# A change to a kernel

A Trainium2 kernel in raw Bass. Each change is traced through the code before it is run; then its result is given, and at the end why.

## The inputs

From the reference program:

~~~python
D_MODEL = 1024
BATCH = 1
SEQ = 256
DEPTH = 1
ATT_HEADS = 8
HEAD_DIM = 64
ATT_WIDTH = ATT_HEADS * HEAD_DIM
CONV_GROUPS = 8
CONV_WIDTH = D_MODEL - ATT_WIDTH
CONV_K = 3
FFN_CONV_K = 3
D_FF = 2816
Q_BLOCK = 128
RMS_EPS = 1e-6
IN_COLS = 3 * ATT_WIDTH + 3 * CONV_WIDTH + 2 * D_MODEL
IN_SPLITS = (ATT_WIDTH, 2 * ATT_WIDTH, 3 * ATT_WIDTH,
             3 * ATT_WIDTH + CONV_WIDTH, 3 * ATT_WIDTH + 2 * CONV_WIDTH,
             3 * ATT_WIDTH + 3 * CONV_WIDTH, 3 * ATT_WIDTH + 3 * CONV_WIDTH + D_MODEL)
GDN_HEADS = 8
GDN_DK = 128
GDN_DV = 128
GDN_CONV = 4
GDN_CHUNK = 64
FOX_HEADS = 8
FOX_DH = 128
FOX_BLOCK = 128
D_FF_2 = 4 * D_MODEL
EPS = 1e-6
GDN_QK_W = GDN_HEADS * GDN_DK
GDN_V_W = GDN_HEADS * GDN_DV
FOX_W = FOX_HEADS * FOX_DH
IN_SPLITS_2 = (GDN_QK_W, GDN_QK_W, GDN_V_W, GDN_V_W, GDN_HEADS, GDN_HEADS,
             FOX_W, FOX_W, FOX_W, FOX_HEADS, D_MODEL, D_MODEL)
N_IN = sum(IN_SPLITS_2)
_drawn_inputs = setup_inputs
def setup_inputs(seed=0):
    out = dict(first_inputs(seed))
    for name, value in second_inputs(seed + 1).items():
        if name != "x":
            out[name + "_2"] = value
    return out
def setup_inputs(seed=0):
    import zlib
    import numpy as np
    out = dict(_drawn_inputs(seed))
    spreads = {}
    factors = {'norm_mix_g_2': 7.848,
     'gdn_norm_g_2': 8.0,
     'fox_q_norm_g_2': 21.394,
     'fox_k_norm_g_2': 8.0,
     'norm_mlp_g_2': 16.811}
    for name, (base, spread) in spreads.items():
        noise = np.random.default_rng([zlib.crc32(name.encode()), seed]).standard_normal(out[name].shape)
        drawn = base * np.exp(spread * noise) if base else spread * noise
        out[name] = __import__('jax').numpy.asarray(drawn.astype(out[name].dtype))
    for name, factor in factors.items():
        out[name] = (out[name] * factor).astype(out[name].dtype)
    return out
~~~

## The kernel

This version passes the check below. Parts that the changes do not touch are left out, as marked.

~~~python
from contextlib import ExitStack
import concourse.bass as bass
from concourse import mybir
F32 = mybir.dt.float32
F32R = mybir.dt.float32r
ALU = mybir.AluOpType
ACT = mybir.ActivationFunctionType
AX = mybir.AxisListType.X
P = 128
T = 256
D = 1024
DC = D // P
# ... lines 13 to 19 left out
NRAW = 3
# ... lines 21 to 32 left out
        self.sem, self.names = sem, names
# ... lines 34 to 38 left out
    def add(self, work):
        self.now.append(work)
# ... lines 41 to 46 left out
class Ticks:
    def __init__(self):
        self.now = 0
    def to(self, n):
        assert n >= self.now
        for _ in range(n - self.now):
            yield
        self.now = n
def squares_at(r):
    return 9 + r + max(r - 4, 0)
def head_at(h):
    return 21 + h + h // 2
BLOCKS_OUT, BLOCKS_IN, INVERT, INVERSES_OUT, INVERSES_IN, START_Y = 33, 40, 47, 55, 59, 65
# ... lines 60 to 68 stand in the diff
def two_blocks(nc, x, norm_mix_pre, w_in, conv_mix_w, w_att_branch, w_conv_branch, w_out, norm_mix_post,
               norm_ffn_pre, w_up, conv_ffn_w, w_down, norm_ffn_post, norm_mix_g_2, w_in_2, gdn_conv_w_2,
               gdn_a_log_2, gdn_dt_bias_2, gdn_norm_g_2, fox_q_norm_g_2, fox_k_norm_g_2, fox_f_bias_2,
               w_proj_gdn_2, w_proj_fox_2, w_out_2, norm_mlp_g_2, w_up_2, w_down_2, out):
    ctx = ExitStack()
    with ctx:
        base = 16640
        off = {"p": 0}
        def at(name, shape, o, dt=F32):
# ... lines 78 to 85 left out
        def sem(name):
            return ctx.enter_context(nc.semaphore(name))
        def steps(name, *names):
            return Steps(sem(name), *names)
# ... lines 90 to 98 left out
        XH = fixed("xh", [P, 8, T], F32R)
        XL = fixed("xl", [P, 8, T], F32R)
# ... lines 101 to 104 left out
        ident = fixed("ident", [P, P])
# ... lines 106 to 114 left out
        M16 = fixed("m16", [P, P])
# ... lines 116 to 118 left out
        CG = {"mix": 0, "ffn": 8, "mix2": 16, "mlp2": 24, "cmix": 32, "gn": 44, "fq": 45, "fk": 46,
# ... lines 120 to 122 left out
        def reg(name, shape, kb, dt=F32, place=0):
            return at(name, shape, R0 + kb * KB + place, dt)
# ... lines 125 to 168 left out
        sums = nc.dram_tensor("sums", [2, NH, T], F32)
# ... lines 170 to 178 left out
        Yt = reg("Yt", [P, 2, 8, P], 32)
        Tm = reg("Tm", [P, 2, 8, P], 40)
        U16 = reg("U16", [P, 16, 16], 48)
# ... lines 182 to 189 stand in the diff
        oSv = FG[:].rearrange("p a (h d) -> p a h d", h=8)
        oaH = reg("oaH", [P, 8, T], 24, F32R, place=MOVES)
        oaL = reg("oaL", [P, 8, T], 32, F32R, place=MOVES)
# ... lines 193 to 198 left out
        PS = [ctx.enter_context(nc.psum_tensor(f"ps{i}", [P, 512], F32)) for i in range(8)]
# ... lines 200 to 207 left out
        def mid(ap, n):
            return ap.unsqueeze(1).broadcast_to([ap.shape[0], n, ap.shape[1]])
        def last(ap, n):
            return ap.unsqueeze(2).broadcast_to([ap.shape[0], ap.shape[1], n])
        def e_of(r):
            hs = slice(4 * (r % 2), 4 * (r % 2) + 4)
            return E1[:, hs, :] if r >= 2 else E0[:, hs, 0:P]
        def sq_of(r):
            return Tm[:, r % 4 // 2, 4 * (r % 2):4 * (r % 2) + 4, :]
# ... lines 217 to 230 left out
        cst = steps("constants", "id0", "id", "np", "on", "tri0", "tri", "uf0", "uf", "ui0", "ui1", "ui", *(f"uv{k}" for k in range(6)),
# ... lines 232 to 270 left out
        spe = steps("small_pe", "proj", "turn", "cum", "gs")
# ... lines 272 to 294 left out
        gns = steps("gdn_squared", "s")
        gnr = steps("gdn_summed", "r")
        gnd = steps("gdn_scale", "e", "i", "D")
# ... lines 298 to 312 stand in the diff
        onA = steps("o_sq", "sq")
        onD = steps("o_dve", "red", "s2", "os", "sc")
        onP = steps("o_pow", "fa")
# ... lines 316 to 341 left out
        def unit_of(src, r0, kc, c0, mode, free=None, k0=0, first=True):
# ... lines 343 to 440 left out
        def sync(e):
            xv = x[0].rearrange("(a p) n -> p a n", p=P)
            chunks = "a (c p) -> (a c) p"
            def weights(u):
                src, s = units[u][0], u % NRAW
# ... lines 446 to 448 left out
                e.dma_start(tile_of(RAW, u), src).then_inc(raw[s], 16)
# ... lines 450 to 455 left out
            for dst, src in ((R1[8:16, :], norm_ffn_pre.rearrange(chunks, p=P)),
# ... lines 457 to 462 left out
                e.dma_start(dst, src).then_inc(ld_rows, 16)
# ... lines 464 to 487 left out
        def gpsimd(e):
# ... lines 489 to 549 left out
            def low(u):
                k, kc = halves_of(u)[1]
                H, L, R = (tile_of(t, u)[:, k:kc, :] for t in (WH, WL, RAW))
                e.wait_ge(*hi("half", 2 * u + 1))
                in_turn()
                signals(e.tensor_tensor(L, R, H.bitcast(F32), ALU.subtract), lop)
# ... lines 556 to 558 left out
            def unit(u, at=None, begins=None):
                if u + AHEAD in POOL_HALF:
                    soon.add(later(lambda: low(u + AHEAD), 4))
                for t in range(1, ticks(u) + 1):
                    if t == at:
                        begins()
                    soon.tick()
                    side.tick()
# ... lines 567 to 689 left out
        def vector(e):
            soon, side = Side(), Side()
            def low(u, h):
                k, kc = halves_of(u)[h]
                H, L, R = (tile_of(t, u)[:, k:kc, :] for t in (WH, WL, RAW))
                e.wait_ge(*hi("half", 2 * u + h))
                e.tensor_tensor(L, R, H.bitcast(F32), ALU.subtract).then_inc(lo.sem)
# ... lines 697 to 703 left out
            def unit(u, at=None, begins=None):
                if u == 0:
                    soon.add(later(lambda: (low(1, 0), low(1, 1)), 1))
                if u + AHEAD < NU:
                    soon.add(lows(u + AHEAD))
                for t in range(1, ticks(u) + 1):
                    if t == at:
                        begins()
                    soon.tick()
                    side.tick()
# ... lines 714 to 719 left out
            def copy(o, i):
                return e.tensor_copy(o, i)
# ... lines 722 to 730 left out
            def x_low(n, gcol, c):
                b = 3 + c // 2
                e.wait_ge(*xth("hi", 8 * turn_of(n) + (c | 1)))
                e.scalar_tensor_tensor(XL[:, c, :], PS[b][:, (c % 2) * 256:(c % 2 + 1) * 256], COLS[:, gcol + c:gcol + c + 1],
                                       XH[:, c, :].bitcast(F32), ALU.mult, ALU.subtract).then_inc(xtl.sem)
# ... lines 736 to 738 left out
            def post(p, u, i, a):
# ... lines 740 to 745 left out
                e.tensor_tensor(FG[:, a, sl], ps, GP[:, sl], ALU.mult).then_inc(pfg.sem)
# ... lines 747 to 750 left out
            def x2_scaled(a):
                e.wait_ge(*nrs("pow", 4 + a))
                e.wait_ge(ld_gn, 16)
                for k in (0, 512):
                    e.scalar_tensor_tensor(XS[:, a, k:k + 512], XRES[:, a, k:k + 512], rs[:, 2 + a:3 + a], GN[:, k:k + 512],
                                           ALU.mult, ALU.mult).then_inc(nsc.sem)
            def x2_low(a, h):
                e.wait_ge(*x2h("hi", 2 * a + h))
                e.tensor_tensor(x2_part(XL, a, h), x2_ps(a, h), x2_part(XH, a, h).bitcast(F32), ALU.subtract).then_inc(x2l.sem)
            def rest_of_cols():
                yield from pause(17)
                e.wait_ge(*gn("rest"))
                copy(COLS[:, 8:275], PS[7][:, 8:275]).then_inc(cols.sem)
# ... lines 764 to 799 left out
            def up_conv(v):
                i = v // 2
                ps, dst, cbase = main_ps(U_UP + v), (ya, yg)[v % 2][i % 2], (CG["cfa"], CG["cfg"])[v % 2]
                for j in range(2):
                    for d in (1, 2):
                        c = cbase + FC1 * (2 - d) + 2 * i + j
                        e.wait_ge(*(fca("y1", v) if d == 1 else fcd(f"y1{j}", v)))
                        mac(dst[:, j, d:T], ps[:, j * 256:j * 256 + T - d], COLS[:, c:c + 1], dst[:, j, d:T]).then_inc(fcd.sem)
# ... lines 808 to 817 left out
            def small():
# ... lines 819 to 821 left out
                copy(gst[:], ps[0:24, 0:256]).then_inc(sdv.sem)
                yield from pause(6)
                e.wait_ge(*spe("turn"))
                copy(gsm[:], ps[:, 256:304].rearrange("p (a n) -> p a n", a=2)).then_inc(sdv.sem)
# ... lines 826 to 829 left out
                e.tensor_tensor(G_g, gsm[:, :, 0:8], mid(hb[:, 0, :], 2), ALU.add).then_inc(sdv.sem)
                e.wait_ge(*sac("ln1"))
                e.tensor_scalar(G_G, G_g, 1.0, 0.0, ALU.mult, ALU.max).then_inc(sdv.sem)
# ... lines 833 to 835 left out
                e.tensor_scalar(hb[:, 1, :], hb[:, 1, :], -1.0, None, ALU.mult).then_inc(sdv.sem)
                e.wait_ge(*sdv("na"))
                e.tensor_tensor(G_g, G_G, mid(hb[:, 1, :], 2), ALU.mult).then_inc(sdv.sem)
                e.wait_ge(*sac("ln2"))
                e.tensor_scalar(tmp3, gsm[:, :, 8:16], -1.0, 0.0, ALU.mult, ALU.max).then_inc(sdv.sem)
                e.wait_ge(*sdv("mx2"))
                e.tensor_tensor(tmp3, tmp3, tmp2, ALU.add).then_inc(sdv.sem)
                e.tensor_tensor(gsm[:, :, 16:24], gsm[:, :, 16:24], mid(hb[:, 2, :], 2), ALU.add).then_inc(sdv.sem)
                e.wait_ge(*sac("ln3"))
                e.tensor_scalar(G_gl, gsm[:, :, 16:24], -1.0, 0.0, ALU.mult, ALU.max).then_inc(sdv.sem)
# ... lines 846 to 848 left out
                e.tensor_scalar(G_lf, G_gl, -1.0, None, ALU.mult).then_inc(sdv.sem)
                yield from pause(6)
                e.wait_ge(*spe("cum"))
                copy(CX[:, 1, :], PS[4][0:NH, 256:512]).then_inc(sdv.sem)
                e.tensor_scalar(CX[:, 0, :], PS[4][0:NH, 0:256], -1.0, None, ALU.mult).then_inc(sdv.sem)
                yield from pause(3)
                e.wait_ge(*spe("gs"))
                copy(gv_[:, 2:5].rearrange("p n a h -> p (n a h)"), PS[5][:, 0:48]).then_inc(sdv.sem)
# ... lines 857 to 869 left out
            def fox_norm(n):
# ... lines 871 to 881 left out
                e.tensor_tensor(heads4(v), heads4(v), last(root, P), ALU.mult).then_inc(fnd.sem)
# ... lines 883 to 910 left out
            def gdn_conv(v):
                ps = main_ps(U_GK + v)
                c0 = CG["gdn"] + 8 * (1, 0, 2)[v // 4] + 2 * (v % 4)
                for j in range(2):
                    for d in (1, 2, 3):
                        c = c0 + j + 24 * (3 - d)
                        dst = half_of(v // 4, slice(d, T), 2 * (v % 4) + j)
                        e.wait_ge(*(gca("y1", v) if d == 1 else gcd(f"y{d - 1}{j}", v)))
                        mac(dst, ps[:, j * 256:j * 256 + T - d], COLS[:, c:c + 1], dst).then_inc(gcd.sem)
                    yield from pause(2)
            def gdn():
# ... lines 922 to 934 left out
                e.tensor_tensor(G_D, G_D, G_beta, ALU.mult).then_inc(gnd.sem)
# ... lines 936 to 938 left out
                for h in range(NH):
                    yield from at.to(max(head_at(h) + 1, squares_at(7) + 3))
                    e.wait_ge(*gkk("p", h))
                    e.scalar_tensor_tensor(gkq[:, h], PS[3 + h % 3][:].rearrange("p (k t) -> p k t", k=2), G_D[:, 0, h:h + 1],
                                           mid(E0[:, h, :], 2), ALU.mult, ALU.mult).then_inc(gat.sem)
                    e.scalar_tensor_tensor(last1[:, h], PS[6 + h % 2][:, 0:T].rearrange("p (k t) -> p k t", k=2), G_D[:, 1, h:h + 1],
                                           mid(E1[:, h, :], 2), ALU.mult, ALU.mult).then_inc(gat.sem)
                yield from at.to(INVERT)
                e.wait_ge(blocks_in, 16)
                e.wait_ge(*b16p("i"))
                for m in range(15):
                    n, k = m + 1, 15 - m
                    t = T16[:, 0:n * k].rearrange("p (i j) -> p i j", i=n)
                    v = Y16[:, 0:n, n:16]
                    if m:
                        e.wait_ge(*b16("s", m - 1))
                    e.tensor_tensor(t, Y16[:, 0:n, m:n].broadcast_to([P, n, k]), U16[:, m:n, n:16].broadcast_to([P, n, k]), ALU.mult
                                    ).then_inc(b16.sem)
                    e.wait_ge(*b16("m", m))
# ... lines 958 to 971 stand in the diff
                yield from at.to(turn_v_at(c) + 2)
                gvs = gv[:, 4 * g:4 * g + 4, a * P:(a + 1) * P]
                e.wait_ge(*ch_pe[c]("tv"))
                e.wait_ge(*gnp("rt"))
                e.tensor_tensor(gvs, heads4(PS[3 + c][:]), last(G_rt[:, a, 4 * g:4 * g + 4], P), ALU.mult).then_inc(ch_dve[c].sem)
            def chain(c):
                a, g = c // 2, c % 2
                Y, Z = (v[:, a, 4 * g:4 * g + 4, :] for v in (Yt, Tm))
                B4 = heads4(PS[3 + c][:])
                pe, me = ch_pe[c], ch_dve[c]
                at = Ticks()
                for i in levels:
                    yield from at.to(level_at(c, i) + 3)
                    e.wait_ge(*pe(f"p{i}"))
                    e.tensor_tensor(Z, B4, mid(ML[:, i, :], 4), ALU.mult).then_inc(me.sem)
                    yield from at.to(level_at(c, i) + 6)
                    e.wait_ge(*pe(f"y{i}"))
                    e.tensor_tensor(Y, Y, B4, ALU.add).then_inc(me.sem)
            def solve(g):
                at = Ticks()
                yield from at.to(solve_at(g) + 4)
                rest = gv[:, 4 * g:4 * g + 4, P:T]
                e.wait_ge(*so_pe[g]("Z"))
                e.tensor_tensor(rest, rest, heads4(PS[5 + g][:]), ALU.subtract).then_inc(so_dve[g].sem)
                if g:
                    yield from at.to(solve_at(g) + 5)
                    side.add(o_norm(0))
                    yield from at.to(solve_at(g) + 11)
                    side.add(o_norm(1))
            def o_norm(a):
# ... lines 1002 to 1004 left out
                e.tensor_reduce(os_, Tm[:, a], AX, ALU.add).then_inc(onD.sem)
                e.tensor_scalar(s2, s2, 1e-6, 128e-6, ALU.add, ALU.mult).then_inc(onD.sem)
                e.wait_ge(*onD("s2", a))
                e.scalar_tensor_tensor(os_, os_, 1.0 / 128, s2, ALU.mult, ALU.add).then_inc(onD.sem)
                yield from pause(4)
                e.wait_ge(*onP("fa", a))
                e.tensor_tensor(oSv[:, a, :, :], oSv[:, a, :, :], last(G_fac[:, a, :], P), ALU.mult).then_inc(onD.sem)
            def o_turn():
                tmps = Tm[:, 0].rearrange("p h d -> p (h d)")
                for i in range(4):
                    tmp = tmps[:, (i % 2) * 512:(i % 2) * 512 + 512]
                    sl = slice(2 * i, 2 * i + 2)
                    e.wait_ge(*otp("t", i))
                    e.wait_ge(*gzs("g", i))
                    if i >= 2:
                        e.wait_ge(*oth("hi", i - 2))
                        e.wait_ge(*otd("lo", i - 2))
                    e.scalar_tensor_tensor(tmp, PS[3 + i][:], COLS[:, CG["gn"]:CG["gn"] + 1], flat(gz[:, sl, :]), ALU.mult,
                                           ALU.mult).then_inc(otd.sem)
                    yield from pause(2)
                    e.wait_ge(*oth("hi", i))
                    e.tensor_tensor(flat(oaL[:, sl, :]), tmp, flat(oaH[:, sl, :]).bitcast(F32), ALU.subtract).then_inc(otd.sem)
                    yield
# ... lines 1028 to 1037 left out
            copy(COLS[:, 0:8], PS[7][:, 0:8]).then_inc(cols.sem)
# ... lines 1039 to 1050 left out
            for i in range(2):
# ... lines 1052 to 1055 left out
                e.tensor_tensor(flat(pp[:]), main_ps(U_CV + 3 * i + 1), flat(ccs[:]), ALU.mult).then_inc(cvd.sem)
# ... lines 1057 to 1060 left out
                e.tensor_tensor(flat(cvy[:]), main_ps(U_CV + 3 * i + 2), flat(cvy[:]), ALU.mult).then_inc(cvd.sem)
# ... lines 1062 to 1071 left out
            for i in range(4):
# ... lines 1073 to 1079 left out
                e.tensor_tensor(flat(m[:]), main_ps(U_YA + i), flat(sga[:, sl, :]), ALU.mult).then_inc(ymd.sem)
# ... lines 1081 to 1116 left out
            low(U_FQ + 1, 0)
            x2_low(0, 0)
            x2_low(0, 1)
# ... lines 1120 to 1127 stand in the diff
            part()
            part(U_FQ + 3)
            side.add(small())
# ... lines 1131 to 1155 left out
            for i in range(4):
# ... lines 1157 to 1159 left out
                e.wait_ge(*gb("g", i))
                e.tensor_tensor(flat(mbv[:, 2 * i:2 * i + 2, :]), main_ps(U_GB + 2 * i + 1), flat(sgb[i % 2][:]), ALU.mult
                                ).then_inc(yb.sem)
# ... lines 1163 to 1169 stand in the diff
                v = sg2[:, sl, :]
                end_of(U_YG + i)
                e.wait_ge(*ga2("g", i))
                e.tensor_tensor(flat(v), main_ps(U_YG + i), flat(v), ALU.mult).then_inc(ygd.sem)
# ... lines 1174 to 1186 left out
            def last_factor(a):
                f = factor[:, a:a + 1]
                e.wait_ge(*nsq("sq", 6 + a))
                e.tensor_scalar(f, ss[:, a:a + 1], 1.0 / D, 1e-6, ALU.mult, ALU.add).then_inc(f3.sem)
# ... lines 1191 to 1193 left out
                e.tensor_tensor(f, f, rs[:, a:a + 1], ALU.mult).then_inc(f3.sem)
# ... lines 1195 to 1216 left out
        def scalar(e):
# ... lines 1218 to 1231 left out
            def unit(u, at=None, begins=None):
                if u == 0:
                    high(1, 0)
                    high(1, 1)
                if u + AHEAD < NU:
                    high(u + AHEAD, 0)
                    soon.add(second_high(u + AHEAD))
                for t in range(1, ticks(u) + 1):
                    if t == at:
                        begins()
                    soon.tick()
                    side.tick()
# ... lines 1244 to 1252 left out
            def copy(o, i, scale=1.0):
                return e.activation(o, i, ACT.Copy, scale=scale)
# ... lines 1255 to 1261 left out
            def x_high(n, gcol, g):
                e.wait_ge(*ntr("turn", 4 * turn_of(n) + g))
# ... lines 1264 to 1275 left out
            def x2_high(a, h):
                e.wait_ge(*x2t("t", 2 * a + h))
                copy(x2_part(XH, a, h), x2_ps(a, h)).then_inc(x2h.sem)
            def attention(s):
                zs, ex, _, d = (att[n][s] for n in range(4))
                z, O, o = PS[3 + 2 * s], PS[7], 64 * s
                me = att_act[s]
                for i in range(4):
                    yield
                    e.wait_ge(*att_pe[s]("z", i))
                    copy(zs[:], z[:, 0:384]).then_inc(me.sem)
                    e.wait_ge(*me("z0", i))
                    e.activation(ex[:], zs[:], ACT.Abs).then_inc(me.sem)
                    e.wait_ge(*me("ab", i))
                    e.activation(ex[:], ex[:], ACT.Exp, scale=-1.0).then_inc(me.sem)
                    e.wait_ge(*me("ex", i))
                    e.activation(ex[:], ex[:], ACT.Ln, bias=1.0).then_inc(me.sem)
                    yield from pause(14)
                    e.wait_ge(*att_pool[s]("kd", i))
                    e.activation(d[:], d[:], ACT.Exp).then_inc(me.sem)
                    yield from pause(3)
                    e.wait_ge(*att_pe[s]("o", i))
                    copy(oH[o:o + 64, i, :], O[o:o + 64, 0:256]).then_inc(me.sem)
                    yield from pause(2)
            def conv_mix_high(i):
                e.wait_ge(*cvd("cb", i))
                copy(ycH[:, 2 * i:2 * i + 2, :], cvy[:]).then_inc(cva.sem)
            def y_att_high(i):
                e.wait_ge(*ymd("s", i))
                copy(m1H[:, 2 * i:2 * i + 2, :], mt[i % 2][:]).then_inc(ymh.sem)
            def up_gelu(i):
# ... lines 1307 to 1311 left out
                copy(fH[:, 2 * i:2 * i + 2, :], ya[i % 2][:]).then_inc(fhi.sem)
            def small_weights_high():
                yield from pause(19)
                e.wait_ge(ld_gsw, 32)
                copy(gswH[:], gsw[:]).then_inc(gwh.sem)
            def small():
# ... lines 1318 to 1345 left out
                for dst, k, landed in ((GR, 1, gates_in), (CS, 0, sums_in)):
                    e.dma_start(dst[:].rearrange("p h t -> p (h t)"), sums[k].rearrange("h t -> (h t)").partition_broadcast(P)
                                ).then_inc(landed, 16)
# ... lines 1349 to 1364 left out
            def fox_norm(n):
# ... lines 1366 to 1368 left out
                dst = (fqT[:, hs, a * P:(a + 1) * P], fkT[:, hs, a, :])[k]
# ... lines 1370 to 1376 left out
                e.activation(dst, heads4(PS[6 + n % 2][:]), ACT.Identity, scale=COLS[:, CG[key]:CG[key] + 1]).then_inc(fnk.sem)
            def fox_attention(s):
# ... lines 1379 to 1381 left out
                me, dv = fox_act[s], fox_dve[s]
                yield from pause(15)
                for i in range(4):
# ... lines 1385 to 1387 left out
                    for n, (u, v) in enumerate(halves):
                        e.activation(sc[:, u:v], sc[:, u:v], ACT.Exp, bias=m0[:, n:n + 1], accum_out=l0[:, n:n + 1]
                                     ).then_inc(me.sem)
                    yield from pause(3)
                    e.wait_ge(*dv("rec", i))
                    for n, (u, v) in enumerate(halves):
                        e.activation(sc[:, u:v], sc[:, u:v], ACT.Identity, scale=l0[:, n:n + 1]).then_inc(me.sem)
                    yield from pause(9)
                    e.wait_ge(*fox_pe[s]("t", i))
                    copy(sT[s][:], S[:, 0:384]).then_inc(me.sem)
                    yield from pause(4)
                    e.wait_ge(*fox_pe[s]("o", i))
                    copy(obH[:, h, :], O[:, 0:256]).then_inc(me.sem)
# ... lines 1401 to 1408 left out
            def silu(dst, v):
                e.wait_ge(*gcd("y31", v))
                e.activation(dst, dst, ACT.Silu).then_inc(gsl.sem)
            def gdn():
                at = Ticks()
                for r in range(8):
                    yield from at.to(squares_at(r) + 1)
# ... lines 1416 to 1429 left out
                yield from at.to(BLOCKS_OUT)
                e.wait_ge(*gat("y", NH - 1))
                for a, src in enumerate((gkq[:, :, 0, 0:P], last1[:, :, 0, :])):
                    e.dma_start(blocks[8 * a:8 * a + 8, 0:P, :].rearrange("h s t -> s h t"), src).then_inc(blocks_out, 16)
                yield from at.to(BLOCKS_IN)
                e.wait_ge(blocks_out, 32)
                for s in range(2):
                    e.wait_ge(*fox_dve[s]("ol", 3))
# ... lines 1438 to 1454 stand in the diff
            def solve(g):
                hsl = slice(4 * g, 4 * g + 4)
                pe, me = so_pe[g], so_act[g]
                at = Ticks()
                for k, step in enumerate(("W0", "o0", "W1", "o1")):
                    yield from at.to(solve_at(g) + (1, 5, 7, 10)[k])
                    a = k // 2
                    e.wait_ge(*pe(step))
                    if step in ("W0", "W1"):
                        copy(gv[:, hsl, a * P:(a + 1) * P], heads4(PS[3 + 2 * a + g][:])).then_inc(me.sem)
                    else:
                        copy(oSv[:, a, hsl, :], heads4(PS[3 + g][:])).then_inc(me.sem)
                        if g:
                            side.add(o_norm(a))
            def o_norm(a):
# ... lines 1470 to 1472 left out
                e.activation(Tm[:, a], oSv[:, a, :, :], ACT.Square).then_inc(onA.sem)
            def o_turn():
                tmps = Tm[:, 0].rearrange("p h d -> p (h d)")
                for i in range(4):
                    yield from pause(2)
                    e.wait_ge(*otd("g", i))
                    copy(flat(oaH[:, 2 * i:2 * i + 2, :]), tmps[:, (i % 2) * 512:(i % 2) * 512 + 512]).then_inc(oth.sem)
                    yield
            def y_gdn_high(i):
                sl = slice(2 * i, 2 * i + 2)
                e.wait_ge(*ygd("s", i))
                copy(mH[:, sl, :], sg2[:, sl, :]).then_inc(ygh.sem)
            def gate(u, dst, done, f=ACT.Sigmoid):
                end_of(u)
                e.activation(dst, main_ps(u).rearrange("p (c t) -> p c t", c=2), f).then_inc(done.sem)
# ... lines 1488 to 1504 left out
            def keep_half(u, a, dst, kept):
                end_of(u, a)
                copy(dst, main_ps(u, a)).then_inc(kept.sem)
# ... lines 1508 to 1512 left out
            for i in range(2):
# ... lines 1514 to 1517 left out
                copy(flat(ccs[:]), main_ps(U_CV + 3 * i)).then_inc(cva.sem)
# ... lines 1519 to 1555 left out
            for v in range(FC1):
                unit(U_UP + v)
                i = v // 2
                dst, cbase = (ya, yg)[v % 2][i % 2], (CG["cfa"], CG["cfg"])[v % 2] + 2 * FC1 + 2 * i
# ... lines 1560 to 1614 left out
            for i in range(2):
                u, sl = U_FV + 2 * i + 1, slice(512 * i, 512 * i + 512)
# ... lines 1617 to 1640 left out
                gate(u, sgb[i % 2][:], gb)
                unit(u + 1)
            for i in range(4):
# ... lines 1644 to 1650 stand in the diff
                if i < 3:
                    soon.add(later(lambda i=i: y_gdn_high(i), 0))
                else:
                    y_gdn_high(i)
            def out2(i, a):
                sl = slice(512 * i, 512 * i + 512)
# ... lines 1657 to 1681 left out
        def tensor(e):
            side = Side()
            def turn(o, i):
                return e.transpose(o, i, ident[:])
            def mul(o, l, r, start=True, stop=True):
                return e.matmul(o, l, r, start=start, stop=stop, skip_group_check=True)
            def unit(u, xh, xl, x_hi=None, x_lo=None, fresh=False, by_parts=False, from_norm=False, at=None, begins=None):
                _, kc, mode, bank, k0, first, done = units[u]
# ... lines 1690 to 1736 left out
            def part(u, a, xh, xl, x_hi, x_lo, at=None, begins=None):
                _, kc, _, bank, k0, first, done = units[u]
# ... lines 1739 to 1742 left out
                for n, (q, j) in enumerate(order):
                    if first and n == 0:
                        e.wait_ge(*frees[bank + a - MAIN])
# ... lines 1746 to 1759 left out
                    if n % 3 == 2:
                        side.tick()
                        if n // 3 + 1 == at:
                            begins()
# ... lines 1764 to 1771 stand in the diff
                        warm(WARM[1])
                    for c in range(8):
                        b, j = 3 + c // 2, c % 2
                        if c in (0, 4):
                            e.wait_ge(*nsc(("lo", "up")[c // 4], 2 * n + a))
# ... lines 1777 to 1782 stand in the diff
                    k = turn(x2_ps(a, h)[:, c, :], XS[:, a, (4 * h + c) * P:(4 * h + c + 1) * P])
                k.then_inc(x2t.sem)
            def x2_hi(a, q):
# ... lines 1786 to 1788 left out
            def turns_of_out2(i, a):
                e.wait_ge(*w2s("s", 2 * i + a))
                for c in range(4 * i, 4 * i + 4):
                    k = turn(PS[3 + c // 2][:, (c % 2) * 256 + a * P:(c % 2) * 256 + (a + 1) * P], XS[:, a, c * P:(c + 1) * P])
# ... lines 1793 to 1802 left out
            def rest_of_gains():
                yield from pause(16)
                e.wait_ge(ld_rows, 16 * N_ROWS)
                e.wait_ge(*cols("g0"))
# ... lines 1807 to 1813 stand in the diff
                rows = slice(o, o + 64)
                me, ac, dv, po = att_pe[s], att_act[s], att_dve[s], att_pool[s]
                for i in range(4):
                    h = s + 2 * i
                    kk, qq = kT[rows, i, :], qT[rows, i, :]
                    e.wait_ge(*qk("qk", 2 + i // 2))
                    if i:
                        e.wait_ge(*ac("z0", i - 1))
                    e.matmul(z[:, 0:256], kk[:, 0:P], qq, start=True, stop=True)
                    e.matmul(z[:, 256:384], kk[:, P:T], qq[:, P:T], start=True, stop=True).then_inc(me.sem)
                    yield from pause(10)
                    e.wait_ge(*po("ks", i))
                    if i:
                        e.wait_ge(*dv("d", i - 1))
# ... lines 1828 to 1833 stand in the diff
                    if i:
                        e.wait_ge(*dv("ol", i - 1))
                    else:
                        e.wait_ge(*cols("rest"))
                    mul(O[rows, 0:256], vS[:, 0, h * 64:(h + 1) * 64], d[:, 0:256], True, False)
                    mul(O[rows, 128:256], vS[:, 1, h * 64:(h + 1) * 64], d[:, 256:384], False, True).then_inc(me.sem)
                    yield from pause(3)
            def small():
# ... lines 1842 to 1844 left out
                for q in range(8):
                    e.wait_ge(*x2_lo(1, q))
                    for j, (l, r) in enumerate(((gswH, XH), (gswL, XH), (gswH, XL))):
# ... lines 1848 to 1851 left out
                for a in range(2):
                    k = e.transpose(ps[:, 256 + 24 * a:280 + 24 * a], gst[:, a * P:(a + 1) * P], ident[0:24, 0:24])
# ... lines 1854 to 1856 left out
                e.wait_ge(*cst("ui"))
                mul(ps4[0:NH, 0:128], G_lf[:, 0, :], UF[:], True, True)
                mul(ps4[0:NH, 128:256], G_lf[:, 0, :], ones[:], True, False)
                mul(ps4[0:NH, 128:256], G_lf[:, 1, :], UF[:], False, True)
# ... lines 1861 to 1865 left out
                e.wait_ge(*cst("ob"))
# ... lines 1867 to 1871 left out
                mul(ps5[:, 40:48], ONE0[:], G_g[:, 1, :], False, True).then_inc(spe.sem)
# ... lines 1873 to 1882 left out
            def fox_attention(s):
                S, O, sc = PS[3 + s], PS[5 + s], sS[s]
                me, ac, dv = fox_pe[s], fox_act[s], fox_dve[s]
                yield from pause(15)
                for i in range(4):
                    h = s + 2 * i
                    e.wait_ge(*fnk("fin", 7))
                    if i:
                        e.wait_ge(*ac("sT", i - 1))
# ... lines 1892 to 1894 left out
                    mul(S[:, 128:384].rearrange("p (a d) -> p a d", a=2), fqT[:, h, 128:256], fkT[:, h]).then_inc(me.sem)
# ... lines 1896 to 1898 left out
                    e.wait_ge(*ac("n1", i))
                    for n in range(3):
                        k = turn(S[:, n * P:(n + 1) * P], sc[:, n * P:(n + 1) * P])
                    k.then_inc(me.sem)
                    yield from pause(4)
                    e.wait_ge(*ac("sT", i))
# ... lines 1905 to 1908 left out
                    mul(O[:, 128:256], fvm[:, 1, h * P:(h + 1) * P], sT[s][:, 256:384], False, True).then_inc(me.sem)
                    yield from pause(3)
            def gdn():
# ... lines 1912 to 1937 left out
                settle(5)
            def turned_v(c):
                a, g = c // 2, c % 2
                at = Ticks()
                yield from at.to(turn_v_at(c))
                e.wait_ge(*gsl("v"))
                e.wait_ge(*gat("y", NH - 1))
                for j in range(4):
                    k = turn(PS[3 + c][:, j * P:(j + 1) * P], gv[:, 4 * g + j, a * P:(a + 1) * P])
                k.then_inc(ch_pe[c].sem)
                if c == 3:
                    settle(7)
            def chain(c):
# ... lines 1951 to 1954 left out
                Y, Z = ([v[:, a, h, :] for h in hs] for v in (Yt, Tm))
                me, ac, dv = ch_pe[c], ch_act[c], ch_dve[c]
                def products(l, r):
                    for j in range(4):
                        k = e.matmul(o[j], l[j], r[j], start=True, stop=True)
# ... lines 1960 to 1979 stand in the diff
                me, ac, dv = so_pe[g], so_act[g], so_dve[g]
                at = Ticks()
                def products(b, *pairs):
                    for j, h in enumerate(hs):
                        for n, (l, r) in enumerate(pairs):
                            k = mul(PS[b][:, j * P:(j + 1) * P], l(h), r(h), n == 0, n == len(pairs) - 1)
                    k.then_inc(me.sem)
                def w(a):
                    return lambda h: gv[:, h, a * P:(a + 1) * P]
                yield from at.to(solve_at(g))
                for n in (g, g + 2):
                    e.wait_ge(*ch_dve[n]("Y2"))
                products(3 + g, (lambda h: Yt[:, 0, h, :], w(0)))
                yield from at.to(solve_at(g) + 3)
                e.wait_ge(*ac("W0"))
                products(5 + g, (lambda h: gkq[:, h, 0, P:T], w(0)))
                products(3 + g, (lambda h: gkq[:, h, 1, 0:P], w(0)))
                yield from at.to(solve_at(g) + 6)
                e.wait_ge(*dv("R1"))
                products(5 + g, (lambda h: Yt[:, 1, h, :], w(1)))
                yield from at.to(solve_at(g) + 9)
                e.wait_ge(*ac("W1"))
                products(3 + g, (lambda h: gkq[:, h, 1, P:T], w(0)), (lambda h: last1[:, h, 1, :], w(1)))
                settle(7)
            def o_turn():
                e.wait_ge(*onD("sc", 1))
                for i in range(4):
                    for j in range(2):
                        for a in range(2):
                            k = turn(PS[3 + i][:, j * 256 + a * P:j * 256 + (a + 1) * P], oSv[:, a, 2 * i + j, :])
                    k.then_inc(otp.sem)
                settle(7)
                yield
            e.wait_ge(*cst("id"))
            warm(WARM[2])
            e.wait_ge(ld_r, 16)
            e.transpose(PS[7][:, 0:8], R1[0:8, :], ident[0:8, 0:8]).then_inc(gn.sem)
# ... lines 2017 to 2048 left out
            part(U_FQ, 0, XH, XL, x2_hi, x2_lo)
            part(U_FQ + 1, 0, XH, XL, x2_hi, x2_lo)
            side.add(fox_norm(0))
            part(U_FQ + 2, 0, XH, XL, x2_hi, x2_lo, at=3, begins=lambda: x2_turn(1, 0))
            x2_turn(1, 1)
            part(U_FQ, 1, XH, XL, x2_hi, x2_lo)
            side.add(small())
            part(U_FQ + 1, 1, XH, XL, x2_hi, x2_lo)
            side.add(fox_norm(1))
            part(U_FQ + 2, 1, XH, XL, x2_hi, x2_lo)
            for n in range(2, 8, 2):
                if n > 2:
                    unit(U_FQ + n, XH, XL)
                unit(U_FQ + n + 1, XH, XL, at=5, begins=lambda n=n: side.add(fox_norm(n)))
# ... lines 2063 to 2072 left out
                    side.add(solve(g))
            for u in range(U_FV, U_GB):
                unit(u, XH, XL, at=6 if u == U_GK + 8 else None, begins=gdn_begins)
            for i in range(4):
# ... lines 2077 to 2083 stand in the diff
                unit(U_WO2 + i, mH, mL, lambda q: ygh("hi", q // 2), lambda q: ygd("lo", q // 2), fresh=i < 2)
                if i % 2:
                    side.add(out2_turned(i // 2))
            for i in range(FC2 // 2):
                unit(U_UP2 + i, XH, XL, **(x_of(3) if i == 0 else {}))
                if i == 0:
                    settle(7)
# ... lines 2091 to 2116 left out
~~~

## The check

Each version is built for the chip and then run in the instruction-level simulator with its race detector on. The run must end, and the outputs must be finite and agree with the reference within bounds. A version can fail by a data race, a semaphore race, a deadlock, NaN or inf, wrong values, a read of memory that it has not written, or a refusal by the build. The simulator fills memory that was never written with NaN and refuses most reads of bytes that still belong to an earlier tile.

## Change 1, to the kernel above

~~~diff
--- before.py
+++ after.py
@@ -60,9 +60,9 @@
 def turn_v_at(c):
     return 54 + 2 * c
 def level_at(c, i):
-    return 75 + 2 * c + 8 * i
+    return 73 + 2 * c + 8 * i
 def solve_at(g):
-    return 106 + 2 * g
+    return 104 + 2 * g
 def pause(n):
     for _ in range(n):
         yield
@@ -182,8 +182,10 @@
         Y16 = reg("Y16", [P, 16, 16], 49)
         T16 = reg("T16", [P, 64], 50)
         Yc = reg("Yc", [P, 16, 16], 51)
+        Z16 = reg("Z16", [P, 16, 16], 52)
+        Zc = reg("Zc", [P, 16, 16], 53)
         blocks = nc.dram_tensor("blocks", [16, P + 1, P], F32)
-        inverses = nc.dram_tensor("inverses", [P, 256], F32)
+        inverses = nc.dram_tensor("inverses", [2, P, 256], F32)
         gz = reg("gz", [P, 8, T], 60)
         sg2 = reg("sg2", [P, 8, T], 68)
         mbv = XS[:].rearrange("p a (c t) -> p (a c) t", t=T)
@@ -298,15 +300,16 @@
         gnp = steps("gdn_root", "rt")
         gkk = steps("gdn_products", "p")
         gat = steps("gdn_decayed", "x", "y")
-        blocks_out, blocks_in, inverses_out, inverses_in = (
-            sem(n) for n in ("blocks_out", "blocks_in", "inverses_out", "inverses_in"))
+        blocks_out, blocks_in, inverses_out, inverses_in, turned_in = (
+            sem(n) for n in ("blocks_out", "blocks_in", "inverses_out", "inverses_in", "turned_in"))
         b16p = steps("blocks_start", "z", "i")
         b16 = steps("blocks_inverse", "m", "s")
+        b16t = steps("blocks_turned", "t")
         levels = range(len(LEVELS))
-        ch_pe = [steps(f"chain_pe{i}", "tv", *(f"{k}{i}" for i in levels for k in ("t", "p", "y"))) for i in range(4)]
-        ch_act = [steps(f"chain_act{i}", *(f"T{i}" for i in levels)) for i in range(4)]
+        ch_pe = [steps(f"chain_pe{i}", "tv", *(f"{k}{i}" for i in levels for k in ("t", "p", "y") if i or k != "t")) for i in range(4)]
+        ch_act = [steps(f"chain_act{i}", *(f"T{i}" for i in levels[1:])) for i in range(4)]
         ch_dve = [steps(f"chain_dve{i}", "rv", *(f"{k}{i}" for i in levels for k in ("U", "Y"))) for i in range(4)]
-        ch_start = [steps(f"chain_start{i}", "Y") for i in range(4)]
+        ch_start = [steps(f"chain_start{i}", "Z", "Y") for i in range(4)]
         so_pe = [steps(f"solve_pe{i}", "W0", "Z", "o0", "W1", "o1") for i in range(2)]
         so_act = [steps(f"solve_act{i}", "W0", "o0", "W1", "o1") for i in range(2)]
         so_dve = [steps(f"solve_dve{i}", "R1") for i in range(2)]
@@ -958,14 +961,22 @@
                     e.tensor_tensor(v, v, t, ALU.subtract).then_inc(b16.sem)
                     if m % 2:
                         yield from at.to(INVERT + (m + 1) // 2)
-                for c in range(4):
+                e.wait_ge(*b16("s", 14))
+                copy(Z16[:], Y16[:].rearrange("p i j -> p j i")).then_inc(b16t.sem)
+                def spread(dst, src, c):
                     a, g = c // 2, c % 2
+                    e.tensor_tensor(dst[:, a, 4 * g:4 * g + 4, :].rearrange("p h (n j) -> p h n j", j=16),
+                                    src[:, 8 * a + 4 * g:8 * a + 4 * g + 4, :].unsqueeze(2).broadcast_to([P, 4, 8, 16]),
+                                    mid(M16[:], 4).rearrange("p h (n j) -> p h n j", j=16), ALU.mult).then_inc(ch_start[c].sem)
+                e.wait_ge(*cst("m2"))
+                for c in range(6):
                     yield from at.to(START_Y + c)
-                    e.wait_ge(inverses_in, 16)
-                    e.wait_ge(*cst("m2"))
-                    e.tensor_tensor(Yt[:, a, 4 * g:4 * g + 4, :].rearrange("p h (n j) -> p h n j", j=16),
-                                    Yc[:, 8 * a + 4 * g:8 * a + 4 * g + 4, :].unsqueeze(2).broadcast_to([P, 4, 8, 16]),
-                                    mid(M16[:], 4).rearrange("p h (n j) -> p h n j", j=16), ALU.mult).then_inc(ch_start[c].sem)
+                    if c < 4:
+                        e.wait_ge(turned_in, 16)
+                        spread(Tm, Zc, c)
+                    if c >= 2:
+                        e.wait_ge(inverses_in, 16)
+                        spread(Yt, Yc, c - 2)
             def turned_v(c):
                 a, g = c // 2, c % 2
                 at = Ticks()
@@ -1120,8 +1131,8 @@
             post(1, U_FQ - 1, 1, 1)
             low(U_FQ + 1, 1)
             low(U_FQ + 2, 0)
+            low(U_FQ + 2, 1)
             x2_scaled(1)
-            low(U_FQ + 2, 1)
             x2_low(1, 0)
             x2_low(1, 1)
             side.add(fox_norm(0))
@@ -1163,7 +1174,7 @@
             for i in range(4):
                 unit(U_GZ + i)
             for i in range(4):
-                unit(U_G2 + i, 5 if i == 1 else None, lambda: side.add(o_turn()))
+                unit(U_G2 + i, 3 if i == 1 else None, lambda: side.add(o_turn()))
             for i in range(4):
                 unit(U_YG + i)
                 sl = slice(2 * i, 2 * i + 2)
@@ -1438,17 +1449,19 @@
                 e.dma_start(U16[:], blocks[:].rearrange("a s t -> (a s t)").rearrange("(p x) -> p x", p=P)[:, 0:16 * P].rearrange(
                     "p (i t) -> p i t", t=P)[:, :, 0:16]).then_inc(blocks_in, 16)
                 yield from at.to(INVERSES_OUT)
-                e.wait_ge(*b16("s", 14))
-                e.dma_start(inverses[:], Y16[:].rearrange("p i j -> p (i j)")).then_inc(inverses_out, 16)
+                e.wait_ge(*b16t("t"))
+                for k, src in enumerate((Z16, Y16)):
+                    e.dma_start(inverses[k], src[:].rearrange("p i j -> p (i j)")).then_inc(inverses_out, 16)
                 yield from at.to(INVERSES_IN)
-                e.wait_ge(inverses_out, 16)
-                e.dma_start(Yc[:], inverses[:].rearrange("p x -> (p x)").rearrange("(a s j) -> s a j", s=P, j=16)
-                            ).then_inc(inverses_in, 16)
+                e.wait_ge(inverses_out, 32)
+                for k, (dst, landed) in enumerate(((Zc, turned_in), (Yc, inverses_in))):
+                    e.dma_start(dst[:], inverses[k].rearrange("p x -> (p x)").rearrange("(a s j) -> s a j", s=P, j=16)
+                                ).then_inc(landed, 16)
             def chain(c):
                 a, g = c // 2, c % 2
                 Z = Tm[:, a, 4 * g:4 * g + 4, :]
                 at = Ticks()
-                for i in levels:
+                for i in levels[1:]:
                     yield from at.to(level_at(c, i) + 1)
                     e.wait_ge(*ch_pe[c](f"t{i}"))
                     copy(Z, heads4(PS[3 + c][:])).then_inc(ch_act[c].sem)
@@ -1644,7 +1657,7 @@
                 unit(U_GZ + i)
                 gate(U_GZ + i, gz[:, 2 * i:2 * i + 2, :], gzs, ACT.Silu)
             for i in range(4):
-                unit(U_G2 + i, 5 if i == 1 else None, lambda: side.add(o_turn()))
+                unit(U_G2 + i, 3 if i == 1 else None, lambda: side.add(o_turn()))
                 gate(U_G2 + i, sg2[:, 2 * i:2 * i + 2, :], ga2)
             for i in range(4):
                 unit(U_YG + i)
@@ -1764,8 +1777,8 @@
             def warm(n):
                 for _ in range(n):
                     mul(PS[7][:, 0:P], ident[:], ident[:])
-            def settle(bank):
-                mul(PS[bank][:, 0:P], ident[0:64, :], ident[0:64, :])
+            def settle(bank, n=16):
+                mul(PS[bank][:, 512 - n:512], ident[0:64, :], ident[0:64, 0:n])
             def norm(n):
                 for a in range(2):
                     if a and n:
@@ -1777,6 +1790,7 @@
                         k = turn(PS[b][:, j * 256 + a * P:j * 256 + (a + 1) * P], XS[:, a, c * P:(c + 1) * P])
                         if a and j:
                             k.then_inc(ntr.sem)
+                settle(7)
             def x2_turn(a, h):
                 e.wait_ge(*nsc(("lo", "up")[h], 4 + a))
                 for c in range(4):
@@ -1807,7 +1821,7 @@
                 for src, n, c in ((R1, 47, 0), (R2, 66, 47), (R3, 66, 113), (R4, 96, 179)):
                     k = e.transpose(PS[7][:, c:c + n], src[0:n, :], ident[0:n, 0:n])
                 k.then_inc(gn.sem)
-                settle(6)
+                settle(6, P)
             def attention(s):
                 _, _, sp_, d = (att[n][s] for n in range(4))
                 z, C, O, o = PS[3 + 2 * s], PS[4 + 2 * s], PS[7], 64 * s
@@ -1828,6 +1842,8 @@
                     mul(C[:, 0:256], TRI[:], sp_[:, 0:256], True, False)
                     mul(C[:, 128:256], ones[:], sp_[:, 256:384], False, True)
                     mul(C[:, 256:384], TRI[:], sp_[:, 256:384], True, True).then_inc(me.sem)
+                    if s:
+                        settle(5)
                     yield from pause(7)
                     e.wait_ge(*ac("w", i))
                     e.wait_ge(*vv("v", 1))
@@ -1960,20 +1976,23 @@
                     k.then_inc(me.sem)
                 at = Ticks()
                 for i in levels:
-                    yield from at.to(level_at(c, i))
                     if i:
+                        yield from at.to(level_at(c, i))
                         e.wait_ge(*dv(f"Y{i - 1}"))
+                        for j in range(4):
+                            k = turn(o[j], Y[j])
+                        k.then_inc(me.sem)
+                    yield from at.to(level_at(c, i) + 2)
+                    if i:
+                        e.wait_ge(*ac(f"T{i}"))
                     else:
                         e.wait_ge(*dv("rv"))
-                        e.wait_ge(*ch_start[c]("Y"))
-                    for j in range(4):
-                        k = turn(o[j], Y[j])
-                    k.then_inc(me.sem)
-                    yield from at.to(level_at(c, i) + 2)
-                    e.wait_ge(*ac(f"T{i}"))
+                        e.wait_ge(*ch_start[c]("Z"))
                     products(AT, Z)
                     yield from at.to(level_at(c, i) + 5)
                     e.wait_ge(*dv(f"U{i}"))
+                    if i == 0:
+                        e.wait_ge(*ch_start[c]("Y"))
                     products(Z, Y)
             def solve(g):
                 hs = range(4 * g, 4 * g + 4)
@@ -2077,7 +2096,7 @@
                 unit(U_GB + 2 * i, XH, XL)
                 unit(U_GB + 2 * i + 1, obH, obL, lambda q: fox_act[q % 2]("oh", q // 2), lambda q: fox_dve[q % 2]("ol", q // 2))
             for u in range(U_GZ, U_YG):
-                unit(u, XH, XL, at=5 if u == U_G2 + 1 else None, begins=lambda: side.add(o_turn()))
+                unit(u, XH, XL, at=3 if u == U_G2 + 1 else None, begins=lambda: side.add(o_turn()))
             for i in range(4):
                 unit(U_YG + i, oaH, oaL, lambda q: oth("hi", q // 2), lambda q: otd("lo", q // 2))
             for i in range(4):
~~~

### Trace

1. Hunks in order.
 - `level_at` and `solve_at` move two ticks earlier.
 - New SBUF `Z16` (1 KiB at 52) and `Zc` (1 KiB at 53). DRAM `inverses` becomes `[2, P, 256]`.
 - New semaphores `turned_in` and `b16t`. `ch_pe` loses `t0`, `ch_act` loses `T0`, `ch_start` becomes Z, Y.
 - VectorE: copy `Y16` transposed into `Z16`, then spread `Zc` into `Tm` and `Yc` into `Yt` over six ticks.
 - VectorE: `low(U_FQ + 2, 1)` moves above `x2_scaled(1)`.
 - `o_turn` begins at tick 3 instead of 5 on VectorE, ScalarE and TensorE.
 - ScalarE: two DMAs out, two in; its `chain` starts at level 1.
 - `settle` writes columns 512-n..511, n = 16 by default. New calls: `settle(7)` after `norm`, `settle(5)` in attention with s = 1; `settle(6, P)` in the gains.
 - TensorE `chain`: no turn at level 0.

2. Is `Zc` the transpose that the turn used to give? `Y16` holds partition p = 8·a + n, a the (chunk, head) index, n the 16-row block. Flat offset of (p, i, j) is a·2048 + n·256 + 16i + j = a·2048 + 16s + j with s = 16n + i. The load `"(a s j) -> s a j"`, s=128, j=16, inverts exactly this. `Z16[p, j, i] = Y16[p, i, j]`, so `Zc[s]` holds row i of the transposed block n. Spreading under `M16` puts it on the 16-wide diagonal. The transpose of a block-diagonal matrix is the block-diagonal of the transposes, so `Tm` gets what turn plus copy gave. Values hold.

3. Copy into `Z16`: `e.wait_ge(*b16("s", 14))` precedes it. The Trainium skill's VectorE page says a same-engine read after write needs a semaphore; this wait supplies it. Source and destination are separate 1 KiB buffers, so no overlap problem arises.

4. DMAs. ScalarE waits `b16t("t")`, which VectorE raises after waiting on s14, so both `Z16` and `Y16` are complete. Two transfers add 16 each to `inverses_out`, and the reader waits for 32, the full total. The loads use separate semaphores, `turned_in` and `inverses_in`, each awaited at 16. No partial count can satisfy a wait. `inverses[k]` is `[P, 256]`, so the rearrangement is legal.

5. VectorE loop, c = 0..5 at ticks 65..70. c=0: Z of chain 0. c=2: Z of chain 2, Y of chain 0. c=3: Z3, Y1. c=5: Y3. Each `ch_start[c]` gets Z, then Y, matching its names. Operands are `[P,4,8,16]` on all three sides, each view inside its buffer.

6. Is `Tm` free at tick 65, when its first chain write used to be ScalarE's at tick 76? `sq_of` used it for squares up to `squares_at(7)` = 19. The squares r < 4 feed the GDN scales: `G_D` enters `gat`. The squares r >= 4 are awaited through `gns("s", 5 + h)` ahead of the head products, which also lead to `gat`. ScalarE waits `gat("y", 7)` before blocks out, then `blocks_out`, `blocks_in`, `b16`, `b16t`, `inverses_out`, `turned_in`. The spread stands at the end of that line. The same line includes `fox_dve[s]("ol", 3)`, awaited before the `U16` load, so buffers that forget attention used in this region are finished as well.

7. `Z16` at 52 and `Zc` at 53: does another live tensor lie there? Visible neighbours are `T16` at 50 (256 bytes), `Yc` at 51 and `gz` at 60. The definitions of the other region tensors are left out. Forget attention's end is ordered before both writes; nothing printed shows an overlap with a tensor that is live then.

8. TensorE level 0, c=0. At tick 75 it waits `dv("rv")`, so VectorE has finished reading PS[3], and `ch_start("Z")`; then `products(AT, Z)` raises p0. VectorE at 76 waits p0 and writes `Z`, raising U0. TensorE at 78 waits U0 and `ch_start("Y")`, then runs `products(Z, Y)`, raising y0. VectorE waits y0 before `Y + B4`, so the spread of `Yt` is complete too. Does `products(Z, Y)` overwrite PS[3] before it is read? U0 is the completion of that read.

9. Counts. `ch_pe`: tv, p0, y0, t1, p1, y1, and so on; the conditional parses as (i) or (k != "t"). The increments are turned_v, two products at level 0, then turn plus two products for later levels. They agree. `ch_act` begins at T1, and ScalarE loops over `levels[1:]`. At level 1 its write to `Z` waits t1, which TensorE issued behind the y0 products; matmuls complete in order, so the old `Z` reads are done.

10. Ticks. The last spread is at 70, the first chain wait at 75. `Y2` is level 2: chain 3 issues y2 at 73+6+16+5 = 100 and VectorE's update comes at 101, before `solve_at(1)` = 106; chain 2 ends at 99, before 104. ScalarE waits for `b16t` at 55, and VectorE reaches that copy at 54 (m=13 yields to 47+7). No cycle.

11. `o_turn` at tick 3. Could VectorE wait on `otp` before it has issued `onD("sc", 1)`, on which TensorE waits? `solve_at` and `o_turn` both moved by two ticks, so the distance between `o_norm(1)` at `solve_at(1) + 11` and `o_turn` is the one it was; the rest of the printed chain moves with them. GpSimd's timing for `fa` is left out; nothing printed ties it to a result that comes after `o_turn`.

12. `low(U_FQ + 2, 1)` earlier. The `lo` order is unchanged, since `x2_scaled` raises `nsc`. It waits for ScalarE's second high half of that unit. A deadlock needs ScalarE to place that half behind `x2_high(1, 0)`. The `x2_high(1, 1)` side is excluded: TensorE turns it only after `part(U_FQ + 2, 0)`, which itself needs the half. ScalarE's lines for (1, 0) are left out.

13. `settle(5)` with s=1. Bank 5 holds z columns 0:384; the write takes 496:512, but the PSUM page guards by bank. The reader is ScalarE's `copy(zs[:], z...)`. Before `settle`, TensorE waited `po("ks", i)` for `sp_`, built from the Ln that follows `z0` of this same i. The read is over. The z groups are closed, so clearing bits harms nothing, and the next z matmul starts afresh.

14. `settle(7)` after `norm`. For later norms, attention's reads of PS[7] feed operands of units already run, and `warm` wrote this bank inside `norm` already. For norm 0 the possible reader is `copy(COLS[:, 0:8], PS[7][:, 0:8])` on VectorE. The write follows the `nsc` waits; if VectorE copies before scaling, it is ordered. Those first lines are left out, so this stays a residual bank-conflict risk.

15. Other `settle` calls keep bank and place and only change columns. In bank 7, `last1` reads columns 0:256 and is awaited through `gat("y", 7)`. The gains occupy 0:275 of PS[7], while their `settle` writes bank 6, as before. The operands, 64 rows by 128 and 64 by 16, are legal for a matmul, and 512-16..511 stays in the bank.

16. Forecast: no certain fault is found. The riskiest new access is the early spread into `Tm`, closed by `e.wait_ge(turned_in, 16)` together with TensorE's `e.wait_ge(*ch_start[c]("Z"))`. Residual risks are the bank-7 write after norm 0 and the placement at 52 and 53. A pass is expected.

Verdict before the run: it passes the check (chance of passing: 80 in 100).

### Result

The version failed with a data race.

~~~text
PsumBankConflict: PSUM bank conflict (core 0): PE WRITE(ps5) and the earlier PE WRITE(ps5) both use PSUM bank 5, partitions 0-31, and nothing orders them: the earlier instruction is PE instruction #352 and engine PE is only synchronized with PE instructions through #351. PSUM collision: two Tensor Engine matmuls from different row tiles (stationary operands at SBUF partitions 0 and 64, tiling mode 64x128) write the same PSUM bank quadrant (partitions 0-127 and 0-127) without ordering. The PE array runs different row tiles of one tiling mode concurrently; on trn2 this is NRT error 1004 (PSUM_COLLISION) at 4 or more fp32 columns per matmul and silently wrong sums at 1-2 columns.
Prior Instruction I-4538 :  PE Matmult out=[dt.float32@ps5_set+496:[[512, 128], [1, 16]]] in=[dt.float32@ident_70_set:[[128, 64], [1, 16]], dt.float32@ident_70_set:[[128, 64], [1, 128]]] start_tensor_calc=True stop_tensor_calc=True tile_size=(64, 128) tile_position=(0, 0) 
Current Instruction I-4620 :  PE Matmult wait:S[att_act1]>=1 out=[dt.float32@ps5_set:[[512, 128], [1, 256]]] in=[dt.float32@qT_88_set+65792:[[1024, 64], [1, 256]], dt.float32@kT_89_set+65792:[[1024, 64], [1, 128]]] start_tensor_calc=True stop_tensor_calc=True tile_size=(64, 128) tile_position=(64, 0) 
~~~

## Why change 1 failed

Another version passed the same check. Against the failing version:

~~~diff
--- before.py
+++ after.py
@@ -1777,8 +1777,8 @@
             def warm(n):
                 for _ in range(n):
                     mul(PS[7][:, 0:P], ident[:], ident[:])
-            def settle(bank, n=16):
-                mul(PS[bank][:, 512 - n:512], ident[0:64, :], ident[0:64, 0:n])
+            def settle(bank, n=16, rows=slice(0, 64)):
+                mul(PS[bank][:, 512 - n:512], ident[rows, :], ident[rows, 0:n])
             def norm(n):
                 for a in range(2):
                     if a and n:
@@ -1843,7 +1843,7 @@
                     mul(C[:, 128:256], ones[:], sp_[:, 256:384], False, True)
                     mul(C[:, 256:384], TRI[:], sp_[:, 256:384], True, True).then_inc(me.sem)
                     if s:
-                        settle(5)
+                        settle(5, rows=rows)
                     yield from pause(7)
                     e.wait_ge(*ac("w", i))
                     e.wait_ge(*vv("v", 1))
~~~

In `attention(1)`, `z` is `PS[3 + 2 * s]`, which is PS[5], and `rows` is 64 to 127. The added `settle(5)` multiplies `ident[0:64, :]`, row tile 0, into PS[5] columns 496:512. It carries no increment. Instruction #352 sits directly behind the C product with `.then_inc(me.sem)`, likely #351. The wait `ac("w", i)` therefore shows TensorE that the C products ended, and nothing about the settle.

At i = 1 the next write of PS[5] is `e.matmul(z[:, 0:256], kk[:, 0:P], qq, ...)` from partitions 64 on. Its wait `ac("z0", i - 1)`, printed as `S[att_act1]>=1`, was met before the settle was issued. The two writes come from different row tiles of mode 64x128 into one bank, unordered. The rule is in the message and in the Trainium skill's PSUM page: software must synchronise row tiles, and disjoint columns do not help.

The repair's `rows` parameter and `settle(5, rows=rows)` put the settle on the same row tile as `z`. That removes the pair, a cure.

Chip harm is unclear. Such a pair that overlaps gives error 1004 with 16 columns. However, the 128-row O products of the same step (`vS[:, 0, ...]` and `vS[:, 1, ...]`) stand between the two, and whether they let the pair overlap is not run.

The trace in hindsight. Step 13 visited the right place and closed it wrongly. It checked the ScalarE reader of `z`, then wrote "the next z matmul starts afresh" and took TensorE's own order as enough. It never compared the row tiles. Printed code showed them: `settle` uses `ident[0:64, :]`, while `rows = slice(o, o + 64)` with `o = 64 * s` gives 64:128 for s = 1. It also showed that the settle has no `then_inc`, and that the wait of the next `z` matmul, `ac("z0", i - 1)`, is for an increment made before the settle.

Step 15 called the 64-row operands legal, which is true of each alone, but did not ask which row tile neighbours them. Step 9 used matmul completion order only for full 128-row products.

Step 14's residual risk at `settle(7)` after `norm` stands unchanged in the passing version, which passed the check; its deciding lines are not printed. The space risk of step 7 is also unchanged there.

To carry over. When a matmul on fewer than 128 partitions is added, compare its operands' start partition with every neighbouring TensorE write of the same PSUM bank quadrant; if the row tiles differ within one tiling mode, use the same row tile or look for a wait or an explicit drain that covers the earlier of the two, since queue order does not serve.
